# A change to a kernel

A Trainium2 kernel in raw Bass. Each change is traced through the code before it is run; then its result is given, and at the end why.

## The inputs

From the reference program:

~~~python
D_MODEL = 1024
BATCH = 1
SEQ = 512
DEPTH = 2
N_MEM = 256
D_FF = 2816
EPS = 1e-6
ROPE_THETA = 10000.0
GLA_HEADS = 4
GLA_DK = 64
GLA_DV = 128
GLA_RANK = 16
GLA_TAU = 16.0
GLA_CHUNK = 64
GLA_WIDTH = GLA_HEADS * GLA_DV
S5_GROUP = 16
S5_WIDTH = D_MODEL - GLA_WIDTH
S5_GROUPS = S5_WIDTH // S5_GROUP
S5_STATE = 64
S5_DT_MIN = 0.001
S5_DT_MAX = 0.1
ATT_HEADS = 8
ATT_KV_HEADS = 2
ATT_HEAD_DIM = D_MODEL // ATT_HEADS
IDX_HEADS = 8
IDX_DIM = 64
TOPK_MAX = 256
Q_BLOCK = 128
XA_HEADS = 4
XA_HEAD_DIM = D_MODEL // XA_HEADS
N_EVEN = (DEPTH + 1) // 2
N_ODD = DEPTH // 2
EV_SIZES = (GLA_HEADS * GLA_DK, GLA_HEADS * GLA_DK, GLA_WIDTH, GLA_WIDTH, GLA_RANK, S5_WIDTH)
OD_SIZES = (ATT_HEADS * ATT_HEAD_DIM, ATT_KV_HEADS * ATT_HEAD_DIM, ATT_KV_HEADS * ATT_HEAD_DIM,
            IDX_HEADS * IDX_DIM, IDX_DIM, IDX_HEADS)
EV_IN = sum(EV_SIZES)
OD_IN = sum(OD_SIZES)
kernel_name = "hybrid_gla_s5_dsa_macaron_memxattn"
~~~

The reference program's inputs, by name, type and shape:

~~~text
x: float32 [1, 512, 1024]
mem: float32 [1, 256, 1024]
positions: int32 [1, 512]
ffn1_norm: float32 [2, 1024]
ffn1_w_gate: float32 [2, 1024, 2816]
ffn1_w_up: float32 [2, 1024, 2816]
ffn1_w_down: float32 [2, 2816, 1024]
mix_norm: float32 [2, 1024]
ev_w_in: float32 [1, 1024, 2064]
ev_w_out: float32 [1, 1024, 1024]
gla_w_alpha: float32 [1, 16, 256]
gla_b_alpha: float32 [1, 256]
gla_norm: float32 [1, 128]
s5_lambda_re: float32 [1, 32, 64]
s5_lambda_im: float32 [1, 32, 64]
s5_log_dt: float32 [1, 32]
s5_B_re: float32 [1, 32, 64, 16]
s5_B_im: float32 [1, 32, 64, 16]
s5_C_re: float32 [1, 32, 16, 64]
s5_C_im: float32 [1, 32, 16, 64]
s5_D: float32 [1, 32, 16]
s5_w_glu: float32 [1, 512, 512]
s5_b_glu: float32 [1, 512]
od_w_in: float32 [1, 1024, 2120]
od_w_out: float32 [1, 1024, 1024]
xa_norm: float32 [2, 1024]
mem_norm: float32 [1024]
xa_wq: float32 [2, 1024, 1024]
xa_wk: float32 [2, 1024, 1024]
xa_wv: float32 [2, 1024, 1024]
xa_wo: float32 [2, 1024, 1024]
ffn2_norm: float32 [2, 1024]
ffn2_w_gate: float32 [2, 1024, 2816]
ffn2_w_up: float32 [2, 1024, 2816]
ffn2_w_down: float32 [2, 2816, 1024]
final_norm: float32 [1024]
~~~

## The kernel

This version passes the check below. Parts that the changes do not touch are left out, as marked.

~~~python
from contextlib import ExitStack
import numpy as np
import concourse.bass as bass
from concourse import mybir
F32 = mybir.dt.float32
F32R = mybir.dt.float32r
I32 = mybir.dt.int32
ALU = mybir.AluOpType
ACT = mybir.ActivationFunctionType
AX = mybir.AxisListType
P = 128
T = 512
# ... lines 13 to 16 left out
FC = FF // P
EPS = 1e-6
BLK = 1024
# ... lines 20 to 56 left out
def od_bank(u):
    return [1, 0][u] if u < 2 else BANKS[u % 4 - 2]
# ... lines 59 to 61 left out
XQ_AT = [109, 299]
LONE = XQ_AT[0] - 1
OD_AT, OD_TILES = 257, 15
OD_V_KS = [range(0, 3), range(3, 6), range(6, 8)]
N_BLOCKS = 381
BANKS = [2, 4, 3, 5]
DOWN_BANKS = [0, 2, 4, 3, 5, 6, 7, 1]
DOWN_FIRST = [5, 6, 7, 0, 1, 2, 3, 4]
DOWN_FIRST_SEVEN = [5, 6, 0, 1, 2, 7, 3, 4]
SSQ_BANK = 0
MEAN_BANK, Y_BANKS = 3, (1, 7)
Y_POOL = (6, 7)
RCOL_BANK = [6, 7]
GLU_BANKS = [0, 1, 0, 1]
OUT_CHUNKS = [(1, k) for k in range(4, 8)] + [(0, k) for k in range(4)]
EV_V_BANKS = [2, 3, 0, 4]
GO_BANKS = [2, 4, 6, 7]
def kv_bank(l, t):
    if l:
        return 1
    return [5, 3][t % 2] if t < 8 else [5, 6, 7, 6][(t - 8) // 2]
KV_FREE_0 = {8: ("kv_out", 7), 10: ("gla_o", 3), 12: ("gla_o", 4), 14: ("kv_out", 10)}
def kv_free(l, t):
    if l and t == 0:
        return ("idx_acc", len(LOGITS))
    if l:
        return ("kv_out", 12 + t if t < 8 else 20 + (t - 8) // 2) if t < 8 or t % 2 == 0 else None
    return ("kv_out", t - 1) if 2 <= t < 8 else KV_FREE_0.get(t)
TAP_BANKS = [1, 0, 1]
WARM = 11
# ... lines 92 to 102 stand in the diff
HALF_T = T // 2
XQ_BASE, OD_BASE = [13, 36], 21
PAIRS = FFN_AT + XQ_AT + [EV_AT, OD_AT]
_SPLITS = [("n0", 8), ("h0", FC), ("n1", 8), ("y", 4), ("glu", 4), ("gla", 4), ("n2", 8), ("xa0", 8),
           ("n3", 8), ("h1", FC), ("n4", 8), ("h2", FC), ("n5", 8), ("att", 8), ("n6", 8), ("xa1", 8),
           ("n7", 8), ("h3", FC)]
BEFORE = {name: sum(n for _, n in _SPLITS[:i]) for i, (name, _) in enumerate(_SPLITS)}
X_LO_NORM = [BEFORE[f"n{i}"] for i in range(8)]
X_LO_HID = [BEFORE[f"h{i}"] for i in range(4)]
X_LO_GLA, X_LO_Y, X_LO_GLU, X_LO_ATT = (BEFORE[i] for i in ("gla", "y", "glu", "att"))
X_LO_XA = [BEFORE["xa0"], BEFORE["xa1"]]
OD_ORDER = [14, 10, 11, 12, 13] + list(range(10))
LOGITS = [(qb, hd + e) for qb, hd in ((3, 0), (2, 0), (3, 2), (2, 2), (3, 4), (2, 4), (3, 6), (2, 6),
                                      (1, 0), (1, 2), (1, 4), (1, 6)) for e in range(2)]
LOGIT_TILES = range(3, 9)
LOGIT_CHUNKS = (1, 5)
WI = IDX_HEADS
UNITS = [(g, qb) for qb in (0, 3, 2, 1) for g in range(2)]
FILL_BEHIND = (0, 1, 2, 3, 6)
UNIT_TR = [sum(qb + 1 for _, qb in UNITS[:i + 1]) for i in range(len(UNITS))]
V_GAIN = 0
V_MEMG = 72
V_GLAN = 80
V_BALPHA = 81
V_D = 83
V_BGLU = 87
V_LRE, V_LIM, V_LDT = 91, 107, 123
# ... lines 130 to 163 left out
def seven_of(f, p):
    return SEVEN_BEFORE[f] + p - SEVEN[f]
def seven_at(f):
    return sorted(SEVEN).index(f)
def is_seven(b):
    return any(FFN_AT[f] + 2 * at <= b < FFN_AT[f] + 2 * FC for f, at in SEVEN.items())
def sevens_before(b):
    return sum(is_seven(x) for x in range(b))
def build_trunk(nc, xT, memT, pos, vecs, w_alpha, s5b, s5bt, s5c, blocks, mats, mask, rows, stream, out):
    with ExitStack() as ctx:
# ... lines 174 to 215 left out
        def area(at, n=T):
# ... lines 217 to 231 left out
        def split_p(hd, mc, part):
            return X[hd // 2][:, 4 + 2 * (hd % 2) + mc, part, :]
        def split_v(hd, part):
            chunk = X[0][:, 2 + hd, part, :] if hd < 2 else X[1][:, hd - 2, part, :]
# ... lines 236 to 249 left out
        def unit(f, name, part):
            return WU[:, seven_units(f)[name][part], :]
        def weight_sum(name):
            return t3[:] if name == "T3" else ps[:, SUM_BANKS[name], :]
        def gate_up(p):
            g, u = (ps[:, BANKS[2 * (p % 2) + e], :] for e in range(2))
# ... lines 256 to 263 left out
        def held(f, name, part):
            at = SEVEN_HELD[name]
            return X[1 - NORM_TO[FFN_NORM[f]]][:, at:at + 2, part, :].rearrange("p a (e t) -> p a e t", e=2)
        def held_chunk(f, name, part, k):
            e = k % 2
            return X[1 - NORM_TO[FFN_NORM[f]]][:, SEVEN_HELD[name] + k // 2, part, e * HALF_T:(e + 1) * HALF_T]
        block = ctx.enter_context(nc.Block())
        @block.sync
        def _(sp):
            def load(b, s, half):
                c = slice(half * HALF, (half + 1) * HALF)
                src = stream[b] if isinstance(b, int) else stream[bass.ds(b, 1)].rearrange("a p n -> p (a n)")
# ... lines 276 to 296 left out
            def plain(first, end):
                n = (end - first) // 2
                with sp.Fori(0, n) as i:
# ... lines 300 to 305 left out
            def seven(f, p):
                g, u, n = FFN_AT[f] + 2 * p, FFN_AT[f] + 2 * p + 1, 3 * (seven_of(f, p) - 1)
                again = p > SEVEN[f]
# ... lines 309 to 325 left out
            for f in sorted(SEVEN):
                plain(first, FFN_AT[f] + 2 * SEVEN[f])
                for p in range(SEVEN[f], FC + 1):
# ... lines 329 to 335 left out
        def _(pool):
# ... lines 337 to 372 left out
            def seven_prepare(f, p):
# ... lines 374 to 382 left out
                if (f, p) == (2, SEVEN[2]):
# ... lines 384 to 393 left out
            while b < N_BLOCKS:
                if is_seven(b):
                    f = max(g for g in SEVEN if FFN_AT[g] < b)
                    for p in range(SEVEN[f], FC):
                        if p - 2 >= SEVEN[f]:
# ... lines 399 to 411 left out
        def _(pe):
# ... lines 413 to 456 left out
            def tile(b, t, x, free=None, beside=None):
                slot, bank = t
                pe.wait_ge(S("half_split"), b + 1)
                if free is not None:
                    pe.wait_ge(*free)
                for k in range(KC):
                    if k == KC // 2:
                        m.then_inc(S("half_done"), 1)
                        pe.wait_ge(split_ready, b + 1)
                    if beside is not None:
                        beside(k)
                    m = tile_k(bank, slot, x, k, k == 0, k == KC - 1)
                m.then_inc(S("block_done"), 1)
            def project(n, at, nt, x, free_sem, free_base, per, waits0, waits1, between=None, beside=None):
# ... lines 471 to 474 left out
                for k in range(KC):
                    if k == KC // 2 and n:
                        pe.wait_ge(split_ready, at + 2)
                    if n == 0 and k == 0:
                        pe.wait_ge(S("x_hi"), 1)
                        for t in range(2):
# ... lines 481 to 483 left out
                            for s in range(2):
                                pe.matmul(ps[:, BANKS[t], :], W[:, t, s, 0:P], X[x][:, 0, 0, :],
                                          start=(s == 0), stop=False)
                        pe.wait_ge(S("x_lo"), 1)
                        for t in range(2):
                            pe.matmul(ps[:, BANKS[t], :], W[:, t, 0, 0:P], X[x][:, 0, 1, :], start=False, stop=False)
                        continue
                    pe.wait_ge(S("x_lo"), X_LO_NORM[n] + k + 1)
                    for t in range(min(2, nt)):
# ... lines 493 to 496 left out
                        m = tile_k(BANKS[t], (at + t) % 2, x, k, k == 0, k == KC - 1)
# ... lines 498 to 500 left out
                            m.then_inc(S("block_done"), 1)
                if beside is not None:
                    beside(0)
                for s, v in waits1:
                    pe.wait_ge(s, v)
                for t in (2, 3):
                    mean_at = (2, 7) if n == 0 else (2, 4)
                    tile(at + t, ((at + t) % 2, BANKS[t]), x,
                         beside=lambda k: mean_square(n) if (t, k) == mean_at else
                         memory_norm(1) if (n, t, k) == (4, 2, 6) else None)
                    if beside is not None:
                        beside(t - 1)
                full, first = (nt - 4) // 4, 1
                if per == 2 and nt <= 8:
                    for t in range(4, nt):
                        tile(at + t, ((at + t) % 2, BANKS[t % 4]), x,
                             (S("up_ready") if t % 2 else S("gate_ready"), free_base + t // 2 - 1))
                    return
                if between is not None:
                    for t in range(4, 8):
                        free = [(S("gate_ready"), free_base + 1), (S("up_ready"), free_base + 1),
                                (free_sem, free_base + 2), (free_sem, free_base + 2)][t - 4]
                        tile(at + t, ((at + t) % 2, BANKS[t % 4]), x, free)
                    between()
                    first = 2
                if full >= first:
                    with pe.Fori(first, 1 + full) as i:
                        for t in range(4):
# ... lines 529 to 535 stand in the diff
                w0 = [(S("h_ready"), 8 * (n - 1) + (3 if f == 2 else 6))] if n else []
                w1 = [(S("h_ready"), 8 * n)] if n else []
                project(n, at, 2 * SEVEN.get(f, FC), x, S("hid_done"), FC * f, 2, w0, w1,
                        (lambda: memory_norm(0)) if f == 0 else None)
                if f in SEVEN:
                    for p in range(SEVEN[f], FC):
                        seven(f, p)
                dn = at + 2 * FC
                order = DOWN_FIRST_SEVEN if f in SEVEN else DOWN_FIRST
                def down_k(slot, d4, b, nn, start, stop):
                    at = order.index(nn) if start else nn
                    c = slice(at * P, (at + 1) * P)
                    ch = [6, 7, 4, 5][d4]
                    return mm3(ps[:, DOWN_BANKS[nn], :], W[:, slot, 0, c], W[:, slot, 1, c],
                               X[xo][:, ch, 0, :], X[xo][:, ch, 1, :], start, stop)
                def down(b, slot, d4, lo, first):
                    pe.wait_ge(S("half_split"), b + 1)
                    pe.wait_ge(S("x_lo"), lo)
                    for i, nn in enumerate(order if first else range(8)):
                        if i == 4:
                            m.then_inc(S("half_done"), 1)
                            pe.wait_ge(split_ready, b + 1)
                        if first and nn == 0:
                            pe.wait_ge(S("std_ready"), n + 1)
                        if first and nn == 1 and f not in SEVEN:
                            pe.wait_ge(S("hid_done"), FC * (f + 1))
                        if first and nn == 1 and f in SEVEN:
                            pe.wait_ge(S("gate_ready"), FC * (f + 1) - 1)
                        if first and nn == 7 and f in SEVEN:
# ... lines 565 to 568 left out
                for d in range(4):
                    down(dn + d, (dn + d) % 2, d, lo0 + d + 1, d == 0)
                with pe.Fori(1, 5) as i:
                    for s in range(4):
                        down(i * 4 + (dn + s), (dn + s) % 2, s, i * 4 + (lo0 + s + 1), False)
                pe.wait_ge(S("half_split"), dn + FC)
                pe.wait_ge(S("x_lo"), lo0 + FC)
                for nn in range(8):
                    if nn == 4:
                        pe.wait_ge(split_ready, dn + FC)
                    m = down_k((dn + 20) % 2, 0, 0, nn, False, False)
# ... lines 580 to 583 left out
                    m = down_k((dn + 21) % 2, 1, 0, nn, False, True)
                    m.then_inc(S("down_out") if nn < 7 else S("block_done"), 1)
            def seven(f, p):
# ... lines 587 to 589 left out
                first = p == SEVEN[f]
                def tokens(i, j):
                    t = slice((i - 1) * HALF_T, i * HALF_T)
                    return lambda k, part: X[x][:, 4 * (j - 1) + k, part, t]
                def summed(name):
                    return lambda k, part: held_chunk(f, name, part, k)
                def product(dst, name, moving, start=False, stop=False):
                    for k in range(4):
                        c = slice(k * P, (k + 1) * P)
                        wh, wl = (unit(f, name, part)[:, c] for part in range(2))
# ... lines 600 to 633 left out
            def out_proj(o, chunks, lo, n_prev_free, beside=None):
# ... lines 635 to 637 left out
                for t in range(8):
# ... lines 639 to 644 left out
                    for k in range(KC):
# ... lines 646 to 652 left out
                        m = mm3(ps[:, BANKS[t % 4], :], W[:, b % 2, 0, c], W[:, b % 2, 1, c],
# ... lines 654 to 693 left out
            def values(at, q, width, banks, between=None):
                per = BLK // width
                b = at + q
                pe.wait_ge(S("half_split"), b + 1)
                for kk in range(per):
                    if kk == per // 2:
# ... lines 700 to 703 left out
                    k = q * per + kk
# ... lines 705 to 725 left out
            def gla():
                def state_step(c):
# ... lines 728 to 733 left out
                    for p in range(2):
                        for e in range(2):
                            m = pe.matmul(ps[64 * e:64 * e + 64, BANKS[c % 2], p * P:(p + 1) * P],
# ... lines 737 to 890 left out
            def od_values():
                for q, ks in enumerate(OD_V_KS):
                    b = OD_AT + q
                    pe.wait_ge(S("half_split"), b + 1)
                    for kk, k in enumerate(ks):
# ... lines 896 to 900 left out
                        for tt in range(4):
# ... lines 902 to 904 left out
                            m = mm3(ps[:, BANKS[tt], 0:2 * P + WI], X[1][:, k, 0, tc], X[1][:, k, 1, tc],
# ... lines 906 to 986 left out
            def cross(l, n, waits0, waits1):
                base, at = XQ_BASE[l], XQ_AT[l]
                def scores(hd):
                    pe.wait_ge(S("proj_out"), base + 2 * hd + 2)
# ... lines 991 to 1001 left out
                def turn(hd):
# ... lines 1003 to 1006 left out
                    for mc in range(2):
                        for qb in range(QB):
                            m = pe.transpose(ps[:, BANKS[2 + mc], qb * P:(qb + 1) * P],
# ... lines 1010 to 1032 left out
                project(n, at, 4, 1, S("proj_out"), base, 1, waits0, waits1)
                def query(t):
                    if t >= 6:
                        pe.wait_ge(S("xa_tl"), 8 * l + t - 5)
                    tile(at + t, ((at + t) % 2, BANKS[t % 4]), 1, (S("proj_out"), base + t - 3))
# ... lines 1038 to 1046 left out
                pe.wait_ge(S("proj_out"), base + 8)
# ... lines 1048 to 1099 left out
            ffn(0)
# ... lines 1101 to 1108 left out
            ffn(1)
            ffn(2)
# ... lines 1111 to 1121 left out
            ffn(3)
# ... lines 1123 to 1125 left out
        def _(act):
# ... lines 1127 to 1143 left out
            def norm(n, between=None):
# ... lines 1145 to 1165 left out
                for k in range(KC if n else 0):
# ... lines 1167 to 1184 left out
                    if n in FFN_NORM and FFN_NORM.index(n) in SEVEN:
# ... lines 1186 to 1191 left out
                if n and n in FFN_NORM and FFN_NORM.index(n) in SEVEN:
# ... lines 1193 to 1213 left out
            def ffn(f, beside=None, behind=None):
# ... lines 1215 to 1218 left out
                def table(q):
                    sl = q % 2
                    m, c, sn = kv[:, 4 * sl * T:(4 * sl + 1) * T], kv[:, (4 * sl + 2) * T:(4 * sl + 3) * T], \
                        kv[:, (4 * sl + 3) * T:(4 * sl + 4) * T]
                    act.wait_ge(S("s5_turn"), q + 1)
                    if q >= 2:
                        act.wait_ge(S(f"tab_out{sl}"), 16)
                    chain(act.activation(sn, m, ACT.Sin, scale=TWO_PI_BELOW))
                    chain(act.activation(m, m, ACT.Abs))
                    chain(act.activation(c, m, ACT.Sin, scale=-TWO_PI_BELOW, bias=epsc[:, 1:2]))
                    act.dma_start(s5_tables[q], kv[:, (4 * sl + 2) * T:(4 * sl + 4) * T]).then_inc(S(f"tab_out{sl}"), 16)
# ... lines 1230 to 1232 left out
                    act.dma_start(area(A_BRAW, 2 * T), s5bt.rearrange("p c j o -> p (c j o)")).then_inc(S("b_raw"), 16)
                seven(f, silu, table)
                dn = at + 2 * FC
                def part(d, d4, used):
                    if used is not None:
                        act.wait_ge(S("block_done"), used)
                    ch = [6, 7, 4, 5][d4]
                    act.activation(X[xo][:, ch:ch + 1, 0, :], hid[:, d, :], ACT.Copy).then_inc(S("x_hi"), 1)
                if f in SEVEN:
                    act.wait_ge(S("m_done"), 3 * SEVEN_BEFORE[f + 1])
                for d in range(4):
                    act.wait_ge(S("hid_done"), FC * f + d + 1)
                    part(slice(d, d + 1), d, None)
                for s in range(1 if f in SEVEN else 0, 2):
                    silu(last, s)
                act.wait_ge(S("hid_done"), FC * (f + 1))
                if beside is not None:
                    beside()
                if f == 1:
                    for d in range(4, 20):
                        part(slice(d, d + 1), d % 4, dn + d - 3)
                        if d in TABLES_BEHIND:
                            tables(TABLES_BEHIND.index(d))
                        if d == TABLES_BEHIND[0]:
                            act.dma_start(area(A_MEM, 4 * T).rearrange("p (k m) -> p k m", m=MEM), memT
                                          ).then_inc(S("mem_in1"), 16)
                        if d == SQUARES_BEHIND:
# ... lines 1260 to 1268 stand in the diff
                    behind()
            def sums_high(f, names):
                for name in names:
                    i = 4 * seven_at(f) + ["S1", "S2", "S4", "S3"].index(name)
                    act.wait_ge(S("s_sum"), i + 1)
                    if name in ("S4", "S3"):
                        act.wait_ge(S("ssq_done"), FFN_NORM[f] + 1)
                    act.activation(held(f, name, 0), token_sum.rearrange("p (a e) t -> p a e t", e=2), ACT.Copy
                                   ).then_inc(S("s_hi"), 1)
            def seven(f, silu, table):
                at = SEVEN[f]
                def aside(p):
                    if f == 0 and p == 1:
                        memory_squares(0)
                    if f == 0 and p == 3:
# ... lines 1284 to 1291 stand in the diff
                        act.wait_ge(*raw_sem(f, p, name))
                        src = raw_of(f, name)
                    else:
                        if name == "T3":
                            act.wait_ge(S("w_sum3"), q + 1)
                        else:
                            act.wait_ge(S("w_sum"), 3 * q + ("T1", "T2", "T4").index(name) + 1)
                        src = weight_sum(name)
                    if name in ("B11", "T1", "T2"):
                        if p > at:
                            act.wait_ge(S("m_done"), 3 * (q - 1) + ("B11", "T1", "T2").index(name) + 1)
                    else:
                        act.wait_ge(S("half_done") if name in ("B22", "B21") else S("block_done"),
                                    b - 1 if name in ("B22", "T3") else b)
                    act.activation(unit(f, name, 0), src, ACT.Copy).then_inc(S("u_hi"), 1)
                def keep(p, name):
                    q, i = seven_of(f, p), ("c1", "c5", "c2").index(name)
                    c11, c21, c12, c22 = gate_up(p)
                    act.wait_ge(S("m_done"), 3 * q + i + 1)
                    before = 3 * (q - 1) + {"c2": 1, "c5": 2, "c1": 0}[name]
                    if before > 0:
                        act.wait_ge(S("m_joined"), before)
                    act.activation(kept(p, name), c12 if name == "c5" else c21, ACT.Copy).then_inc(S("m_kept"), 1)
                def third_sum():
                    act.wait_ge(S("s_lo"), 4 * seven_at(f) + 3)
                    act.activation(token_sum, quarter_of(1, 1), ACT.Copy).then_inc(S("gained"), 1)
                    sums_high(f, ("S3",))
                if f == 2:
                    memory(1)
# ... lines 1321 to 1359 left out
            def memory(l):
                act.wait_ge(S("mssq_done"), l + 1)
                act.wait_ge(S("rstd_ready"), [1, 5][l])
                act.activation((t3 if l else std)[:, 0:MEM], ps[:, 1, 0:MEM], ACT.Sqrt, bias=epsc[:, 0:1]
                               ).then_inc(S("mstd"), 1)
            def memory_split(l):
                m = area(A_MEM, 4 * T).rearrange("p (k m) -> p k m", m=MEM)
                act.wait_ge(S("mem_n"), 8 * l + 8)
                act.wait_ge(S("block_done"), FFN_AT[2 * l] + 2 * FC)
                for k in range(KC):
                    act.activation(memX[:, k, 0, :], m[:, k, :], ACT.Copy).then_inc(S("mem_hi"), 1)
# ... lines 1371 to 1536 left out
            def odd_inputs():
# ... lines 1538 to 1542 left out
                for u in range(OD_TILES):
# ... lines 1544 to 1549 left out
                    if u == 0:
                        act.wait_ge(S("rcol_ready"), 2)
                        for tt in range(4):
                            act.wait_ge(S("wi_ready"), tt + 1)
                            act.activation(od_val[:, tt, :], ps[:, BANKS[tt], 0:2 * P],
# ... lines 1555 to 1604 left out
            def cross(l):
# ... lines 1606 to 1614 left out
                def copies(hd):
                    for mc in range(2):
                        act.wait_ge(S("xa_tr"), 8 * l + 2 * hd + mc + 1)
                        act.activation(split_p(hd, mc, 0), ps[:, BANKS[2 + mc], :], ACT.Copy).then_inc(S("xa_t"), 1)
# ... lines 1619 to 1638 left out
                exps(3)
                upper(1)
                copies(3)
                upper(2)
                upper(3)
            kv_next = [0]
            def fill(l, n):
                for _ in range(n):
                    if kv_next[0] < 16:
                        kv_out(l, kv_next[0])
                        kv_next[0] += 1
            def piece(b, q):
                c = quarter(0, q)
                act.dma_start(raw[:, b, c], stream[b][:, c]).then_inc(S(f"raw{b}a") if q else S(f"piece{b}a"), 16)
            piece(0, 0)
            act.dma_start(vec[:], vecs).then_inc(S("vec_in"), 16)
            piece(0, 1)
            piece(1, 1)
            norm(0)
            ffn(0, lambda: memory_split(0), s5_begin)
            norm(1)
            s5_weights()
            s5()
            gla()
            norm(2, lambda k: kv_out(0, 9 + k) if k in (2, 4, 6) else None)
            cross(0)
            norm(3)
# ... lines 1666 to 1672 stand in the diff
            attention(lambda n: fill(1, n))
            norm(6)
            cross(1)
            norm(7)
            ffn(3)
            norm(8)
            for k in range(KC - len(Y_POOL)):
                act.wait_ge(S("y_ready"), k + 1)
                act.dma_start(out[:, k, :], h[:, k, :]).then_inc(S("out_done"), 16)
            act.wait_ge(S("out_done"), 16 * KC)
        @block.vector
        def _(dve):
            step = [0]
            def chain(ins):
                step[0] += 1
                ins.then_inc(S("dve_step"), 1)
                dve.wait_ge(S("dve_step"), step[0])
            def lo_of(dst, src, hi_ap, count):
                dve.wait_ge(S("x_hi"), count)
                dve.tensor_tensor(dst, src, hi_ap.bitcast(F32), ALU.subtract).then_inc(S("x_lo"), 1)
            def norm(n, factor, mm_sem, mm_base, banks):
                to = NORM_TO[n] if n < 8 else None
                def lower(k):
                    if to is None:
                        return
                    dve.wait_ge(S("x_hi"), X_LO_NORM[n] + k + 1)
                    dve.scalar_tensor_tensor(X[to][:, k, 1, :], h[:, k, :], gain(n, k),
# ... lines 1700 to 1750 left out
                if n and n in FFN_NORM and FFN_NORM.index(n) in SEVEN:
# ... lines 1752 to 1780 left out
            def norm_after_out(n, o):
                norm(n, 1.0, None, (None, o), [BANKS[t % 4] for t in range(8)])
            def ffn(f, beside=None, behind=None):
                at, xo = FFN_AT[f], 1 - NORM_TO[FFN_NORM[f]]
                def gate(i, s):
                    dve.wait_ge(S("block_done"), i * 4 + (at + 2 * s + 1))
                    dve.tensor_tensor(tg[:, s, :], ps[:, BANKS[2 * s], :], rstd[:], ALU.mult
                                      ).then_inc(S("gate_ready"), 1)
                    dve.wait_ge(S("block_done"), i * 4 + (at + 2 * s + 2))
                    dve.tensor_tensor(tu[:, s, :], ps[:, BANKS[2 * s + 1], :], rstd[:], ALU.mult
# ... lines 1791 to 1794 left out
                    dst = hid[:, j:j + 1, :] if isinstance(i, int) else hid[:, bass.ds(j, 1), :]
                    dve.tensor_tensor(dst, sg[:, s:s + 1, :], tu[:, s:s + 1, :], ALU.mult
                                      ).then_inc(S("hid_done"), 1)
                def part(d, d4, count):
                    ch = [6, 7, 4, 5][d4]
                    dve.wait_ge(S("x_hi"), count)
                    dve.tensor_tensor(X[xo][:, ch:ch + 1, 1, :], hid[:, d, :],
                                      X[xo][:, ch:ch + 1, 0, :].bitcast(F32), ALU.subtract
                                      ).then_inc(S("x_lo"), 1)
                def low_part(d):
                    part(slice(d, d + 1), d % 4, X_LO_HID[f] + d + 1)
                last = FC // 2 - 1
                seven(f, gate, low_part)
                base = X_LO_HID[f]
                if f not in SEVEN:
                    dve.wait_ge(S("hid_done"), FC * f + 4)
                    for d in range(4):
                        low_part(d)
                    for s in range(2):
                        gate(last, s)
                dve.wait_ge(S("hid_done"), FC * (f + 1))
                if beside is not None:
                    beside()
                if f == 0:
                    steps = s5_all_weights()
                    for d in range(4, 20):
                        part(slice(d, d + 1), d % 4, base + d + 1)
                        if 5 <= d < 19:
                            next(steps)
                elif f == 1:
                    for d in range(4, 20):
                        low_part(d)
                        if d in TABLES_BEHIND:
                            tables(TABLES_BEHIND.index(d))
# ... lines 1829 to 1837 stand in the diff
                    behind()
            def seven(f, gate, low_part):
                at = SEVEN[f]
                def add(p, name):
                    q = seven_of(f, p)
                    b11, b12, b21, b22 = (raw_of(f, x) for x in ("B11", "B12", "B21", "B22"))
                    if name == "T1":
                        dve.wait_ge(*raw_sem(f, p, "B11"))
                        dve.wait_ge(*raw_sem(f, p, "B12"))
                        if p == at:
                            dve.wait_ge(S("s_lo"), 4 * seven_at(f) + 4)
                        else:
                            dve.wait_ge(S("u_lo"), 3 * q - 2)
                        ins = dve.tensor_tensor(weight_sum("T1"), b12, b11, ALU.subtract)
                    elif name == "T2":
                        dve.wait_ge(*raw_sem(f, p, "B22"))
                        dve.wait_ge(S("w_sum"), 3 * q + 1)
                        dve.wait_ge(S("u_hi"), 7 * q + 2)
                        ins = dve.tensor_tensor(weight_sum("T2"), b22, weight_sum("T1"), ALU.subtract)
                    else:
                        dve.wait_ge(*raw_sem(f, p, "B21"))
                        dve.wait_ge(S("w_sum"), 3 * q + 2)
                        dve.wait_ge(S("u_hi"), 7 * q + 3)
                        ins = dve.tensor_tensor(weight_sum("T4"), b21, weight_sum("T2"), ALU.subtract)
                    ins.then_inc(S("w_sum"), 1)
                def low(p, name):
                    dve.wait_ge(S("u_hi"), 7 * seven_of(f, p) + {"T1": 2, "T2": 3, "T4": 7}[name])
                    dve.tensor_tensor(unit(f, name, 1), weight_sum(name), unit(f, name, 0).bitcast(F32), ALU.subtract
# ... lines 1866 to 1880 left out
                def up_out(p):
# ... lines 1882 to 1884 left out
                    dve.tensor_tensor(tu[:, s, :], ps[:, BANKS[2 * s + 1], :], rstd[:], ALU.mult
                                      ).then_inc(S("up_ready"), 1)
                def gate_out(p):
                    s = p % 2
                    dve.wait_ge(S("m_joined"), 3 * seven_of(f, p) + 3)
                    dve.tensor_tensor(tg[:, s, :], ps[:, BANKS[2 * s], :], rstd[:], ALU.mult
                                      ).then_inc(S("gate_ready"), 1)
                parts = s5_constants()
                def aside(p):
                    if f == 0 and p == 1:
                        memory_sum(0)
                    if f == 0 and p in CONSTANTS_AT:
                        next(parts)
                    if f == 0 and p == 4:
                        memory_root(0)
                        memory(0)
                    if f == 0 and TABLES_AT <= p < TABLES_AT + 4:
                        turns(p - TABLES_AT)
# ... lines 1903 to 1920 left out
                add(at, "T2")
                low(at, "T1")
                add(at, "T4")
                low(at, "T2")
                gate((at - 1) // 2, (at - 1) % 2)
                for p in range(at, FC):
                    more = p + 1 < FC
                    if p > at:
                        join(p - 1, "C11")
                        gate_out(p - 1)
                    low(p, "T4")
                    if more:
                        add(p + 1, "T1")
                    if p == at:
                        join(p, "C12")
                        add(p + 1, "T2")
                        join(p, "C22")
                        low(p + 1, "T1")
                    else:
                        if more:
                            add(p + 1, "T2")
                        join(p, "C12")
                        if more:
                            low(p + 1, "T1")
                        join(p, "C22")
                    if more:
                        add(p + 1, "T4")
# ... lines 1948 to 1953 stand in the diff
                        low_part(1)
                join(FC - 1, "C11")
                last, s = FC - 1, (FC - 1) % 2
                gate_out(last)
                dve.wait_ge(S("up_ready"), FC * (f + 1))
                dve.wait_ge(S("silu"), FC * (f + 1))
                dve.tensor_tensor(hid[:, last, :], sg[:, s, :], tu[:, s, :], ALU.mult).then_inc(S("hid_done"), 1)
                low_part(2)
                low_part(3)
            def ev_out(t):
                dve.wait_ge(S("block_done"), EV_AT + t + 1)
                if t < 4:
                    dve.tensor_tensor(by_offset(Pt[t]), ps[:, BANKS[t], :].rearrange("p (k s) -> p k s", s=STRIDE),
                                      rstd[:].rearrange("p (k s) -> p k s", s=STRIDE), ALU.mult
                                      ).then_inc(S("proj_out"), 1)
                else:
                    r = slice(0, 2 * RANK if t == 4 else P)
                    dve.tensor_tensor(Pt[t][r, :], ps[r, EV_BANKS[(t - 4) % 3], :], rstd[r, :], ALU.mult
                                      ).then_inc(S("proj_out"), 1)
            def tile_out(at, t):
                dve.wait_ge(S("block_done"), at + t + 1)
                dve.tensor_tensor(Pt[t], ps[:, BANKS[t % 4], :], rstd[:], ALU.mult).then_inc(S("proj_out"), 1)
            def rstd_columns(l):
                dve.wait_ge(S("rcol_mm"), l + 1)
                dve.tensor_copy(col[:, 16:20], ps[:, RCOL_BANK[l], :].rearrange("p (t n) -> p t n", n=P)[:, :, 0]
                                ).then_inc(S("rcol_ready"), 1)
                dve.wait_ge(S("rcol_ready"), l + 1)
# ... lines 1981 to 1994 left out
            def memory(l):
                m = area(A_MEM, 4 * T).rearrange("p (k m) -> p k m", m=MEM)
                for k in range(KC):
                    g = vec[:, V_MEMG + k:V_MEMG + k + 1]
                    dve.scalar_tensor_tensor(m[:, k, :], m[:, k, :], g, std[:, MEM:T], ALU.mult, ALU.mult
                                             ).then_inc(S("mem_n"), 1)
                dve.wait_ge(S("mem_n"), 8 * l + 8)
            def memory_split(l):
                m = area(A_MEM, 4 * T).rearrange("p (k m) -> p k m", m=MEM)
                for k in range(KC):
                    dve.wait_ge(S("mem_hi"), 8 * l + k + 1)
                    dve.tensor_tensor(memX[:, k, 1, :], m[:, k, :], memX[:, k, 0, :].bitcast(F32), ALU.subtract
                                      ).then_inc(S("mem_lo"), 1)
# ... lines 2008 to 2024 left out
            def s5_constants():
# ... lines 2026 to 2032 left out
                yield
                chain(dve.tensor_tensor(th, lr, dt, ALU.mult))
                exact_exp(mag, th)
                yield
# ... lines 2037 to 2042 left out
                chain(dve.tensor_tensor(pl, th, ph, ALU.subtract))
                yield
                dve.wait_ge(S("th_trig"), 2)
                chain(dve.tensor_tensor(l_r, tn(7), mag, ALU.mult))
                chain(dve.tensor_tensor(l_i, tn(8), mag, ALU.mult))
                chain(dve.tensor_copy(ab_i, l_i))
                chain(dve.tensor_scalar(ab_r, l_r, 1.0, None, ALU.subtract))
                den, t1 = tn(5), tn(6)
                chain(dve.tensor_tensor(den, lr, lr, ALU.mult))
                chain(dve.tensor_tensor(t1, li, li, ALU.mult))
                chain(dve.tensor_tensor(den, den, t1, ALU.add))
                chain(dve.reciprocal(den, den))
                chain(dve.tensor_tensor(fr, ab_r, lr, ALU.mult))
                chain(dve.tensor_tensor(t1, ab_i, li, ALU.mult))
                chain(dve.tensor_tensor(fr, fr, t1, ALU.add))
                chain(dve.tensor_tensor(fr, fr, den, ALU.mult))
                chain(dve.tensor_tensor(fi, ab_i, lr, ALU.mult))
                chain(dve.tensor_tensor(t1, ab_r, li, ALU.mult))
                chain(dve.tensor_tensor(fi, fi, t1, ALU.subtract))
                chain(dve.tensor_tensor(fi, fi, den, ALU.mult))
                yield
                chain(dve.tensor_tensor(mag, mag, mag, ALU.mult))
                chain(dve.tensor_tensor(mag, mag, mag, ALU.mult))
                def times(dst, x, y):
                    xr, xi, yr, yi = powers[:, x, :], powers[:, x + 1, :], powers[:, y, :], powers[:, y + 1, :]
                    chain(dve.tensor_tensor(tn(3), xi, yi, ALU.mult))
                    chain(dve.tensor_tensor(powers[:, dst, :], xr, yr, ALU.mult))
                    chain(dve.tensor_tensor(powers[:, dst, :], powers[:, dst, :], tn(3), ALU.subtract))
# ... lines 2071 to 2081 stand in the diff
                for c in (TWO_PI_1, TWO_PI_2, TWO_PI_3):
                    chain(dve.scalar_tensor_tensor(x, k, -c, x, ALU.mult, ALU.add))
            def turns(q):
                if q == 0:
                    dve.wait_ge(S("time_in"), 16)
                time = area(A_TIME).rearrange("p (j k) -> p j k", j=4)
                ph = sc5[:, C_PH + 4 * q:C_PH + 4 * q + 4].unsqueeze(2).to_broadcast([P, 4, NK])
                pl = sc5[:, C_PL + 4 * q:C_PL + 4 * q + 4].unsqueeze(2).to_broadcast([P, 4, NK])
                a, b = (kv[:, (4 * (q % 2) + i) * T:(4 * (q % 2) + i + 1) * T].rearrange("p (j k) -> p j k", j=4)
                        for i in range(2))
                chain(dve.tensor_tensor(a, time, ph, ALU.mult))
                chain(dve.tensor_scalar(b, a, MAGIC, MAGIC, ALU.add, ALU.subtract))
                chain(dve.tensor_tensor(a, a, b, ALU.subtract))
                chain(dve.tensor_tensor(b, time, pl, ALU.mult))
                chain(dve.tensor_tensor(a, a, b, ALU.add))
                chain(dve.tensor_scalar(b, a, MAGIC, MAGIC, ALU.add, ALU.subtract))
                dve.tensor_tensor(a, a, b, ALU.subtract).then_inc(S("s5_turn"), 1)
            def by_group(x):
                return x.rearrange("p (j o) -> p j o", j=16)
            def power(at):
                return (powers[:, at + c, :].unsqueeze(2).to_broadcast([P, 16, 32]) for c in range(2))
            def s5_all_weights():
                for m in range(STRIDE):
                    yield from s5_output_weights(m)
                for i in range(STRIDE - 1):
                    yield from s5_input_weights(i)
            def s5_output_weights(m):
                if m == 0:
# ... lines 2110 to 2121 left out
                yield
# ... lines 2123 to 2125 left out
                yield
            def s5_input_weights(i):
# ... lines 2128 to 2137 left out
                yield
# ... lines 2139 to 2141 left out
                yield
# ... lines 2143 to 2170 left out
            def gla():
                def state_step(c):
# ... lines 2173 to 2175 left out
                    for p in range(2):
                        src = ps[:, BANKS[c % 2], p * P:(p + 1) * P]
# ... lines 2178 to 2322 left out
            def indexer_weights():
                for tt in range(4):
                    dve.tensor_scalar(col[:, 32 + 8 * tt:40 + 8 * tt], ps[:, BANKS[tt], 2 * P:2 * P + WI],
# ... lines 2326 to 2420 left out
            def cross(l):
                at, base = XQ_AT[l], 0
# ... lines 2423 to 2441 left out
                def weights_lower(hd):
                    for mc in range(2):
                        dve.wait_ge(S("xa_t"), 8 * l + 2 * hd + mc + 1)
                        dve.tensor_tensor(split_p(hd, mc, 1), ps[:, BANKS[2 + mc], :], split_p(hd, mc, 0).bitcast(F32),
# ... lines 2446 to 2474 left out
                lower(2)
                lower(3)
            dve.memset(ones[:], 1.0 / D).then_inc(S("ones_set"), 1)
            dve.wait_ge(S("ones_set"), 1)
            dve.tensor_copy(ones_r[:], ones[:]).then_inc(S("ones_set"), 1)
            dve.memset(epsc[:, 0:1], EPS).then_inc(S("eps_set"), 1)
            dve.memset(epsc[:, 1:2], float(np.pi / 2)).then_inc(S("eps_set"), 1)
            norm(0, 1.0, None, (0,), None)
            ffn(0, lambda: memory_split(0))
            norm_after_ffn(1, 0)
            for t in range(4):
                ev_out(t)
            dve.wait_ge(S("blocks_in"), 16)
            s5_tap(0)
            s5_tap(1)
            s5_tap(2)
            rstd_columns(0)
            ev_out(4)
            s5()
            gla_sums()
            s5_out(3)
            s5_lower(2)
            gla_decay()
            s5_lower(3)
            gla()
            norm_after_out(2, 0)
            cross(0)
# ... lines 2502 to 2508 stand in the diff
            norm_after_out(6, 2)
            cross(1)
            norm_after_out(7, 3)
            ffn(3)
            norm_after_ffn(8, 3)
            dve.wait_ge(S("rstd_rows"), 1)
            for k in range(KC - len(Y_POOL)):
                dve.scalar_tensor_tensor(h[:, k, :], h[:, k, :], gain(8, k), ps[:, Y_BANKS[0], :], ALU.mult, ALU.mult
                                         ).then_inc(S("y_ready"), 1)
def wide(w):
    k, n = w.shape
    return w.reshape(k // P, P, n // P, P).transpose(2, 1, 0, 3)
def rows_of(w, per):
    k, n = w.shape
    return w.reshape(k // P // per, per, P, n).transpose(0, 2, 1, 3)
def lay_out(inp):
    f = np.float32
    a = {k: np.asarray(v) for k, v in inp.items()}
    def chunks(m):
        return np.ascontiguousarray(m.T.reshape(KC, P, -1).transpose(1, 0, 2))
    def cols(v):
        return v.reshape(-1, P).T
    def pad(w):
        return np.concatenate([w, np.zeros((w.shape[0], P - w.shape[1]), f)], axis=1)
    blocks = []
    def add(b):
        blocks.append(b.reshape(b.shape[0], P, BLK))
    def ffn(name, l):
        gate, up = wide(a[f"{name}_w_gate"][l]), wide(a[f"{name}_w_up"][l])
        add(np.stack([gate, up], axis=1).reshape(2 * FC, P, KC, P))
        down = rows_of(a[f"{name}_w_down"][l], 1).reshape(FC, P, 8, P)
        down[0] = down[0][:, DOWN_FIRST_SEVEN if 2 * l + (name == "ffn2") in SEVEN else DOWN_FIRST]
        add(down)
    def memory(l):
        wv = a["xa_wv"][l]
        return list(wide(a["xa_wk"][l])) + [
            b for quarter in range(4) for b in rows_of(wv[:, quarter * MEM:(quarter + 1) * MEM], 4)]
    ev, od = a["ev_w_in"][0], a["od_w_in"][0]
    q, k, v, r, al, u = np.split(ev, np.cumsum([256, 256, 512, 512, 16]), axis=1)
    ffn("ffn1", 0)
# ... lines 2549 to 2552 left out
    region = {f"{kind}{t}": b for kind, each in (("k", memory(0)), ("g", glu), ("o", outs)) for t, b in enumerate(each)}
# ... lines 2554 to 2557 left out
    ffn("ffn2", 0)
    ffn("ffn1", 1)
# ... lines 2560 to 2563 left out
        for kk, at in zip(ks, (0, 2 * P + WI, 4 * P + 2 * WI) if b < 2 else (0, HALF)):
# ... lines 2565 to 2567 left out
    for b in memory(1):
# ... lines 2569 to 2572 left out
    ffn("ffn2", 1)
# ... lines 2574 to 2620 left out
~~~

## The check

Each version is built for the chip and then run in the instruction-level simulator with its race detector on. The run must end, and the outputs must be finite and agree with the reference within bounds. A version can fail by a data race, a semaphore race, a deadlock, NaN or inf, wrong values, a read of memory that it has not written, or a refusal by the build. The simulator fills memory that was never written with NaN and refuses most reads of bytes that still belong to an earlier tile.

## Change 1, to the kernel above

~~~diff
--- before.py
+++ after.py
@@ -92,11 +92,12 @@
 X_PIECES = [0, 1, 2, 3, 4, 6]
 NORM_TO = [0, 1, 1, 1, 0, 1, 1, 1]
 FFN_NORM = [0, 3, 4, 7]
-CONSTANTS_AT, TABLES_AT = [2, 3, 5, 6, 7], 8
+CONSTANTS_AT, TABLES_AT = [2, 3, 5, 6], 7
 OUT_NORM = [2, 3, 6, 7]
-SEVEN = {0: 14, 1: 3, 2: 4, 3: 3}
+SEVEN = {0: 13, 1: 3, 2: 4, 3: 3}
 TABLES_BEHIND, SQUARES_BEHIND = (8, 13), 17
 SEVEN_BEFORE = {f: sum(FC - at for g, at in SEVEN.items() if g < f) for f in range(5)}
+POWERS_AT = range(SEVEN[0] + 1, SEVEN[0] + 7)
 SUMS_AT = {1: "S2", 5: "S4", 6: "S3"}
 SUM_BANKS = {"T1": 6, "T2": 7, "T4": 0}
 SECOND_BANK = 1
@@ -529,7 +530,8 @@
                             need = (i * 2 + (t // 2 - 1) if per == 2 else i * 4 + (t - 3)) + free_base
                             tile(i * 4 + (at + t), ((at + t) % 2, BANKS[t]), x, (free_sem, need))
                 for t in range(4 + 4 * full, nt):
-                    tile(at + t, ((at + t) % 2, BANKS[t % 4]), x, (free_sem, free_base + t - 3))
+                    need = free_base + (t // 2 - 1 if per == 2 else t - 3)
+                    tile(at + t, ((at + t) % 2, BANKS[t % 4]), x, (free_sem, need))
             def ffn(f):
                 n, at = FFN_NORM[f], FFN_AT[f]
                 x, xo = NORM_TO[n], 1 - NORM_TO[n]
@@ -1260,9 +1262,14 @@
                             memory_squares(1)
                     act.wait_ge(S("msq_added"), 16)
                 else:
-                    with act.Fori(1, 5) as i:
+                    with act.Fori(1, 3 if f == 2 else 5) as i:
                         for s in range(4):
                             part(bass.ds(i * 4 + s, 1), s, i * 4 + (dn + s - 3))
+                    if f == 2:
+                        memory_split(1)
+                        with act.Fori(3, 5) as i:
+                            for s in range(4):
+                                part(bass.ds(i * 4 + s, 1), s, i * 4 + (dn + s - 3))
                 for d in (20, 21):
                     part(slice(d, d + 1), d % 4, dn + d - 3)
                 if behind is not None:
@@ -1284,8 +1291,8 @@
                         memory(0)
                     if f == 0 and p == CONSTANTS_AT[2] + 1:
                         s5_constants()
-                    if f == 0 and TABLES_AT <= p < TABLES_AT + 4:
-                        table(p - TABLES_AT)
+                    if f == 0 and TABLES_AT < p <= TABLES_AT + 4:
+                        table(p - TABLES_AT - 1)
                 def high(p, name):
                     q, b = seven_of(f, p), FFN_AT[f] + 2 * p
                     if name in ("B11", "B22", "B21"):
@@ -1666,7 +1673,7 @@
             act.dma_start(area(A_POS + T).bitcast(I32), pos.to_broadcast([P, T])).then_inc(S("pos_in"), 16)
             ffn(1)
             norm(4)
-            ffn(2, lambda: memory_split(1))
+            ffn(2)
             norm(5)
             odd_inputs()
             kv_next[0] = 0
@@ -1829,9 +1836,14 @@
                         if d == SQUARES_BEHIND:
                             memory_sum(1)
                 else:
-                    with dve.Fori(1, 5) as i:
+                    with dve.Fori(1, 3 if f == 2 else 5) as i:
                         for s in range(4):
                             part(bass.ds(i * 4 + s, 1), s, i * 4 + (base + s + 1))
+                    if f == 2:
+                        memory_split(1)
+                        with dve.Fori(3, 5) as i:
+                            for s in range(4):
+                                part(bass.ds(i * 4 + s, 1), s, i * 4 + (base + s + 1))
                 for d in (20, 21):
                     part(slice(d, d + 1), d % 4, base + d + 1)
                 if behind is not None:
@@ -1948,6 +1960,8 @@
                     up_out(p)
                     if more:
                         low(p + 1, "T2")
+                    if f == 0 and p in POWERS_AT:
+                        next(parts)
                     if not more:
                         dve.wait_ge(S("hid_done"), FC * f + 4)
                         low_part(0)
@@ -2071,11 +2085,14 @@
                     chain(dve.tensor_tensor(tn(3), xi, yr, ALU.mult))
                     chain(dve.tensor_tensor(powers[:, dst + 1, :], xr, yi, ALU.mult))
                     chain(dve.tensor_tensor(powers[:, dst + 1, :], powers[:, dst + 1, :], tn(3), ALU.add))
+                yield
                 times(L_POW + 2, L_POW, L_POW)
+                yield
                 times(L_POW + 4, L_POW + 2, L_POW)
+                yield
                 for m in range(1, STRIDE):
                     times(G_POW + 2 * m, G_POW, L_POW + 2 * (m - 1))
-                yield
+                    yield
             def reduce_angle(x, k):
                 chain(dve.tensor_scalar(k, x, 0.15915494309189535, MAGIC, ALU.mult, ALU.add))
                 chain(dve.tensor_scalar(k, k, MAGIC, None, ALU.subtract))
@@ -2502,7 +2519,7 @@
             norm_after_out(3, 1)
             ffn(1)
             norm_after_ffn(4, 1)
-            ffn(2, lambda: (memory(1), memory_split(1)))
+            ffn(2, lambda: memory(1))
             norm_after_ffn(5, 2)
             odd_inputs()
             attention()
~~~

### Trace

1. Hunks in order.
- Constants: `CONSTANTS_AT` loses 7; `TABLES_AT` goes 8 to 7; `SEVEN[0]` goes 14 to 13; new `POWERS_AT = range(14, 20)`.
- PE `project` tail: the wait value for `per == 2`.
- ACT `ffn`: for f = 2 the part loop is cut in two around `memory_split(1)` (memX, `mem_hi`).
- ACT `aside`: `table(p - 8)` at p = 8..11, on kv.
- ACT call: `ffn(2)` loses its beside.
- DVE `ffn`: the same cut for f = 2 (memX, `mem_lo`).
- DVE `seven`: `next(parts)` at p in `POWERS_AT`.
- `s5_constants`: more yields.
- DVE call: beside is `memory(1)` alone.

2. Tail wait. FC = 2816/128 = 22. For f = 0, nt = 26 and full = (26-4)//4 = 5. Tiles 4..7 are explicit, then `pe.Fori(2, 6)` covers 8..23, so the tail holds 24 and 25. Would the old formula stall? It gives 21, with only 13 hidden tiles possible before the seven-product part. The new formula gives 24//2-1 = 11 and 25//2-1 = 11. Tile 24 reuses BANKS[0] and tile 25 BANKS[1], last used by tiles 20 and 21, which are pair 10. `hid_done` reaches 11 when pair 10 is multiplied, after both PSUM reads on DVE. The value is exact and reachable. With f = 1 (nt 6) and f = 2 (nt 8) the function returns earlier, f = 3 likewise, and `per == 1` keeps t-3.

3. Parity of the new start. Pair 13 takes banks `BANKS[2 * (13 % 2) + e]`, i.e. 3 and 5. An odd start already occurs for f = 1 and f = 3, through the same functions. DVE calls `gate((at - 1) // 2, (at - 1) % 2)` = gate(6, 0), pair 12. SP runs `plain(first, FFN_AT[f] + 2 * SEVEN[f])`, an even count of 26 blocks if it starts at 0. `SEVEN_BEFORE` becomes 0, 9, 28, 46, 65, and the printed waits (`3 * q`, `7 * q + 2`, `3 * SEVEN_BEFORE[f + 1]`) are all derived from it. The SP and Pool bodies are left out, so their buffer choice cannot be traced.

4. Generator count. STRIDE follows from the behind work: `if 5 <= d < 19` makes 14 calls, and 2·STRIDE + 2·(STRIDE-1) = 14 gives STRIDE = 4. The constants generator yields: 4 up to the fi block; 5 after mag and `def times`; 6 and 7 around the two L_POW products; 8, 9, 10 after m = 1, 2, 3. Calls: 4 in `CONSTANTS_AT`, then p = 14..19 gives 6, total 10. Call 5 squares mag twice and stops; call 6 computes L_POW+2; call 7 computes L_POW+4; calls 8..10 compute G_POW+2, +4, +6 from L_POW, +2, +4. There is no StopIteration and no power is missing. All p are below 22, and `f == 0` guards them.

5. Are powers finished before their reader? `s5_all_weights` advances first at d = 5, after `seven` has returned on the same engine. Each producer goes through `chain`, which waits on its own `dve_step`, so the same-engine read after write, which the Trainium skill (VectorE page) calls unsafe without a semaphore, is covered. Is an input destroyed meanwhile? `turns` writes only kv and reads sc5 at C_PH and C_PL. The new order puts turns before the powers; previously the powers ran first and turns still found its inputs. Outside the constants generator itself, tn(3), mag and L_POW are not written by any printed line between p = 6 and p = 19. Where tn lies is left out.

6. Turn and table timing. turns(q) runs on DVE at p = 7..10, table(q) on ACT at p = 8..11. C_PH/C_PL come with part three at p = 5, before p = 7. table(0) waits `s5_turn` >= 1, given at DVE p = 7: no cycle. The risk is turns(2) at p = 9: it overwrites kv slot 0, which table(0) on ACT reads and rewrites at p = 8. `turns` has no wait on ACT. Formerly table(0) was at 8 and turns(2) at 10, so the distance shrank by one pair.

7. What orders them? DVE multiplies `sg[:, s:s + 1, :]` into hid in gate(p), so it must have silu(p). Take four arrangements of aside against silu and gate. If DVE does gate(9) first, it has seen silu(9), which ACT issues after aside(8). If DVE does aside(9) after only gate(8), it has seen silu(8), safe only when ACT does aside(8) before silu(8). The one bad arrangement is ACT silu-then-aside with DVE aside-then-gate.

8. Can the bad arrangement exist? At p = 6 DVE's fourth part runs `dve.wait_ge(S("th_trig"), 2)`, and ACT runs `s5_constants()` at `CONSTANTS_AT[2] + 1` = 6, which by its name and place supplies th_trig. Under the bad arrangement DVE aside(6) would wait for ACT aside(6), which waits through silu(6) for gate(6), behind DVE aside(6): a deadlock. Those positions are the same in the passing version, so that arrangement is excluded. In table(0), m is last read through `chain`, and ACT is strict FIFO, so silu's later increment also covers completion. turns(3) against table(1) is the same case. c and sn are guarded by `tab_out` as before.

9. Ends of the range. ACT's last table is at p = 11 and DVE's last turn at p = 10; the last plain pair is 12. Even if the final pair has no aside, 11 is inside. `time_in` is waited one pair earlier; its issuer is left out. A cycle would need that DMA to hang on pair 7, which no printed line shows. Whether kv serves another writer at p = 7 is left out too.

10. Split in ffn(2), ACT side. Fori(1,3) does d = 4..11, then `memory_split(1)`, Fori(3,5) does 12..19, and 20, 21 follow: every d once. The waits i*4 + (dn+s-3) are unchanged: at i = 3, s = 0, dn+9 for d = 12. `memory_split` waits `mem_n` >= 16, given by DVE's memory(1) in beside before its own loop, and block_done >= FFN_AT[2]+44 = dn, which part d = 4 already exceeded.

11. DVE side and a possible cycle. DVE completes d = 4..11, then waits `mem_hi` 9..16. ACT reaches that point after part 11, which waits block_done dn+8, i.e. PE down(7), needing x_lo for d = 7: DVE passed that. After the split both go to d = 12. No cycle. `x_hi` and `x_lo` counts are untouched because the split uses `mem_hi` and `mem_lo`.

12. Is a late memX write unsafe? It moves later, after hid is complete, and its source `area(A_MEM)` is finished in memory(1), which ends with its wait on `mem_n`. Part writes X[xo] chunks 4..7, which for f = 2 is X[1], while memX is a view of X[0]. The later PE readers' waits are left out; the split still precedes norm(5) and odd_inputs on both engines. f = 0 keeps Fori(1,5) on ACT and f = 3 on both.

13. Weighing. No printed line gives a fault. The riskiest new access is turns(2) overwriting kv slot 0 one pair after table(0); the hid multiply's wait on silu, together with the th_trig placement, closes it. Residual risk sits in the left-out SP/Pool code for the start at 13, in aliasing of kv and tn, and in other users of A_MEM during the down product. The forecast is a pass.

Verdict before the run: it passes the check (chance of passing: 77 in 100).

### Result

The version passed the check. It also gave the right result on a Trainium2 chip.

## Why change 1 passed

A near version deadlocked:

~~~text
DeadlockException: Deadlock detected!
simulate(): machine quiescent with 48 timeline(s) still parked — deadlock:
  core 0 I-114: parked on SemWait { wait: SyncWait { sync_type: semaphore, id: 112, ant_name: Some("half_split"), wait_mode: sem_ge_imm, wait_value: Some(28), wait_reg: None }, receive_overhead_ns: 0 }
  core 0 I-1293: parked on SemWait { wait: SyncWait { sync_type: semaphore, id: 126, ant_name: Some("u_hi"), wait_mode: sem_ge_imm, wait_value: Some(4), wait_reg: None }, receive_overhead_ns: 35 }
[cut]
~~~

From that version to this one:

~~~diff
--- before.py
+++ after.py
@@ -531,5 +531,6 @@
                             tile(i * 4 + (at + t), ((at + t) % 2, BANKS[t]), x, (free_sem, need))
                 for t in range(4 + 4 * full, nt):
-                    tile(at + t, ((at + t) % 2, BANKS[t % 4]), x, (free_sem, free_base + t - 3))
+                    need = free_base + (t // 2 - 1 if per == 2 else t - 3)
+                    tile(at + t, ((at + t) % 2, BANKS[t % 4]), x, (free_sem, need))
             def ffn(f):
                 n, at = FFN_NORM[f], FFN_AT[f]
~~~

The easiest place to break is the tail of PE `project`. With `SEVEN[0]` at 14, nt is 28 and full is (28-4)//4 = 6, so `range(4 + 4 * full, nt)` is empty for f = 0. At 13, nt is 26, full is 5, and tiles 24 and 25 enter the tail with per = 2 for the first time. `free_sem` is `hid_done`, which counts pairs.

The line `need = free_base + (t // 2 - 1 if per == 2 else t - 3)` asks 11 for both tiles. That is exactly pairs 0 to 10, and so covers pair 10 (tiles 20 and 21), the last users of the two banks.

The near version asked `free_base + t - 3`, 21 for tile 24. Pair 12 needs tile 24 itself, so `hid_done` can reach only 12 and PE parks for ever. Its message says "machine quiescent", with waits on `half_split` 28 and `u_hi` 4. Neither is tile 24's own wait: that needs `half_split` 25, then `hid_done` 21. The two shown are likely downstream, on engines preparing blocks and units PE never releases; the PE wait is probably among the cut lines. The deciding rule, that a wait may not exceed what can be incremented before it, comes from the code. The one changed expression removed the deadlock.

The trace in hindsight. The forecast was right. Step 2 decided it: it found the tail newly entered with tiles 24 and 25, rejected 21, and showed 11 to be both reachable and sufficient. The recount agrees on 10 generator calls for 10 yields, `SEVEN_BEFORE` 0, 9, 28, 46, 65, and tables at p = 8 to 11 behind turns at 7 to 10.

Steps 7 and 8 rested on inference: the positions of `aside`, `silu` and `gate` in the pair loop, and the th_trig increment, are left out. Steps 3, 5, 9 and 12 rested on left-out SP and Pool bodies, the place of tn, other uses of kv and the later memX waits. The pass settles those doubts for the simulator, and the separate chip run gave the right result.

To carry over. When a changed count makes a formerly empty remainder loop run, compute its wait values for the first and last trip in the unit the semaphore counts (here pairs, not tiles), and check both that they can be reached and that they cover the last user of the bank.
